# A change to a kernel

A Trainium2 kernel in Tile. Each change is traced through the code before it is run; then its result is given, and at the end why.

## The inputs

From the reference program:

~~~python
D_MODEL = 2048
BATCH = 1
SEQ = 256
DEPTH = 2
N_MIXERS = 2
N_ATTN_LAYERS = (DEPTH + N_MIXERS - 1) // N_MIXERS
N_RNN_LAYERS = DEPTH // N_MIXERS
GRID_W = 64
ROPE_THETA = 10000.0
HEAD_DIM = 128
N_Q_HEADS = D_MODEL // HEAD_DIM
N_KV_HEADS = 4
GQA_GROUP = N_Q_HEADS // N_KV_HEADS
Q_BLOCK = 128
ROPE_AXIS_DIM = HEAD_DIM // 2
ROPE_FREQS = ROPE_AXIS_DIM // 2
QKV_DIM = (N_Q_HEADS + 2 * N_KV_HEADS) * HEAD_DIM
D_RNN = D_MODEL
RNN_BLOCK_W = 256
RNN_BLOCKS = D_RNN // RNN_BLOCK_W
CONV_W = 4
CONV_LEFT = 2
CONV_RIGHT = CONV_W - 1 - CONV_LEFT
LRU_C = 8.0
D_FF = -(-8 * D_MODEL // (3 * 256)) * 256
EPS = 1e-6
kernel_name = "hybrid_axial_gqa_rglru_encoder"
_drawn_inputs = setup_inputs
def setup_inputs(seed: int = 0) -> dict:
    key = jax.random.key(seed)
    ks = jax.random.split(key, 24)
    f32 = jnp.float32
    def nrm(k, shape, fan_in):
        return jax.random.normal(k, shape, f32) * (fan_in ** -0.5)
    def small(k, shape, scale=0.01):
        return jax.random.normal(k, shape, f32) * scale
    u = jax.random.uniform(ks[15], (N_RNN_LAYERS, 2, D_RNN), f32, minval=0.9, maxval=0.999)
    s_lam = u ** (1.0 / LRU_C)
    rnn_lambda = jnp.log(s_lam) - jnp.log1p(-s_lam)
    return {
        "x": jax.random.normal(ks[0], (BATCH, SEQ, D_MODEL), f32),
        "norm_mix": 1.0 + small(ks[1], (DEPTH, D_MODEL), 0.02),
        "norm_ffn": 1.0 + small(ks[2], (DEPTH, D_MODEL), 0.02),
        "attn_w_qkv": nrm(ks[3], (N_ATTN_LAYERS, D_MODEL, QKV_DIM), D_MODEL),
        "attn_q_gain": 1.0 + small(ks[4], (N_ATTN_LAYERS, HEAD_DIM), 0.02),
        "attn_k_gain": 1.0 + small(ks[5], (N_ATTN_LAYERS, HEAD_DIM), 0.02),
        "attn_w_o": nrm(ks[6], (N_ATTN_LAYERS, N_Q_HEADS * HEAD_DIM, D_MODEL), N_Q_HEADS * HEAD_DIM),
        "rnn_w_in": nrm(ks[7], (N_RNN_LAYERS, D_MODEL, 2 * D_RNN), D_MODEL),
        "rnn_conv_w": nrm(ks[8], (N_RNN_LAYERS, CONV_W, D_RNN), CONV_W),
        "rnn_conv_b": small(ks[9], (N_RNN_LAYERS, D_RNN)),
        "rnn_w_a": nrm(ks[10], (N_RNN_LAYERS, 2, RNN_BLOCKS, RNN_BLOCK_W, RNN_BLOCK_W), RNN_BLOCK_W),
        "rnn_b_a": small(ks[11], (N_RNN_LAYERS, 2, D_RNN)),
        "rnn_w_i": nrm(ks[12], (N_RNN_LAYERS, 2, RNN_BLOCKS, RNN_BLOCK_W, RNN_BLOCK_W), RNN_BLOCK_W),
        "rnn_b_i": small(ks[13], (N_RNN_LAYERS, 2, D_RNN)),
        "rnn_lambda": rnn_lambda,
        "rnn_w_out": nrm(ks[14], (N_RNN_LAYERS, D_RNN, D_MODEL), D_RNN),
        "ffn_w_gate": nrm(ks[16], (DEPTH, D_MODEL, D_FF), D_MODEL),
        "ffn_w_up": nrm(ks[17], (DEPTH, D_MODEL, D_FF), D_MODEL),
        "ffn_w_down": nrm(ks[18], (DEPTH, D_FF, D_MODEL), D_FF),
    }
def setup_inputs(seed=0):
    import zlib
    import numpy as np
    out = dict(_drawn_inputs(seed))
    spreads = {}
    factors = {'norm_mix': 3.765,
     'norm_ffn': 2.669,
     'attn_q_gain': 8.0,
     'attn_k_gain': 8.0,
     'rnn_b_a': 44.938,
     'rnn_b_i': 32.626,
     'rnn_conv_b': 3.228}
    for name, (base, spread) in spreads.items():
        noise = np.random.default_rng([zlib.crc32(name.encode()), seed]).standard_normal(out[name].shape)
        drawn = base * np.exp(spread * noise) if base else spread * noise
        out[name] = __import__('jax').numpy.asarray(drawn.astype(out[name].dtype))
    for name, factor in factors.items():
        out[name] = (out[name] * factor).astype(out[name].dtype)
    return out
~~~

## The kernel

This version passes the check below.

~~~python
from contextlib import ExitStack
from functools import partial
import numpy as np
import concourse.bacc as bacc
import concourse.bass as bass
import concourse.tile as tile
from concourse import mybir
from concourse._compat import with_exitstack
from concourse.bass_utils import run_bass_kernel_spmd
F32 = mybir.dt.float32
F32R = mybir.dt.float32r
AF = mybir.ActivationFunctionType
ALU = mybir.AluOpType
AX = mybir.AxisListType
P = 128
S = 256
D = 2048
KT = D // P
NQ = 16
NKV = 4
GROUP = NQ // NKV
NBLK = 8
DFF = 5632
PARTS = [16, 14, 14]
HALF = 8
COMMON = {"ss", "sq", "nv", "nr", "rsq_t", "fg", "fu"}
EPS = 1e-6
LRU_C = 8.0
GRID_W = 64
GELU_C = 0.7978845608028654
PK = {}
_o = 0
for _n, _w in (
    ("norm_mix", 32), ("norm_ffn", 32), ("conv_w", 64), ("conv_b", 16),
    ("b_a", 32), ("b_i", 32), ("lam", 32), ("gains", 4),
):
    PK[_n] = _o
    _o += _w
PKW = _o
@with_exitstack
def trunk(ctx, tc, w, out):
    nc = tc.nc
    act, dve, pool, pe, sync = nc.scalar, nc.vector, nc.gpsimd, nc.tensor, nc.sync
    cst = ctx.enter_context(tc.tile_pool(name="cst", bufs=1))
    wp = ctx.enter_context(tc.tile_pool(name="wp", bufs=3))
    xp = ctx.enter_context(tc.tile_pool(name="xp", bufs=16))
    tp = ctx.enter_context(tc.tile_pool(name="tp", bufs=2))
    scope = [tp]
    ps_a = ctx.enter_context(tc.tile_pool(name="ps_a", bufs=4, space=bass.MemoryType.PSUM))
    ps_m = ctx.enter_context(tc.tile_pool(name="ps_m", bufs=4, space=bass.MemoryType.PSUM))
    uid = [0]
    def nm(s):
        uid[0] += 1
        return f"{s}_{uid[0]}"
    def tmp(tag, shape=(P, S), dt=F32, bufs=2):
        pl = tp if tag in COMMON else scope[-1]
        return pl.tile(list(shape), dt, tag=tag, name=nm(tag), bufs=bufs)
    def load_w(src, kt, pieces=1):
        parts = []
        for a in range(0, kt, HALF):
            n = min(HALF, kt - a)
            raw = wp.tile([P, HALF, P], F32, tag="raw", name=nm("raw"), bufs=6)
            hi = wp.tile([P, HALF, P], F32R, tag="hi", name=nm("hi"), bufs=5)
            lo = wp.tile([P, HALF, P], F32R, tag="lo", name=nm("lo"), bufs=5)
            for i in range(0, n, n // pieces):
                sl = slice(i, i + n // pieces)
                sync.dma_start(out=raw[:, sl, :], in_=src[:, a + i : a + sl.stop, :])
                act.copy(hi[:, sl, :], raw[:, sl, :])
                dve.tensor_tensor(lo[:, sl, :], raw[:, sl, :], hi[:, sl, :].bitcast(F32), ALU.subtract)
            parts += [(hi[:, i, :], lo[:, i, :]) for i in range(n)]
        return parts
    order = [(w["w_qkv"][h % 24], KT) for h in range(NQ, NQ + 24)]
    order += [(w["w_o"][j], KT) for j in range(KT)]
    def ffn_order(l):
        at = np.cumsum([0] + PARTS)
        units = [[(w[f"w_{m}{l}"][i], KT) for m in ("gate", "up")] for i in range(at[-1])]
        seq = units[: at[1]]
        for p, n in enumerate(PARTS):
            more = units[at[p + 1] : at[p + 2]] if p + 1 < len(PARTS) else []
            seq += more[:1] + [[(w[f"w_down{l}_{p}"][j], n) for j in range(KT)]] + more[1:]
        return sum(seq, [])
    order += ffn_order(0)
    for b in range(NBLK):
        order += [(w["w_in"][k + 2 * b + i], KT) for k in (0, KT) for i in range(2)]
    order += [(w["w_out"][j], KT) for j in range(KT)]
    order += ffn_order(1)
    loaded = []
    taken = [0]
    def chunk(ahead=1):
        n = taken[0]
        taken[0] += 1
        while len(loaded) < min(n + 1 + ahead, len(order)):
            loaded.append(load_w(*order[len(loaded)], pieces=1 if loaded else 2))
        got, loaded[n] = loaded[n], None
        return got
    clock = [0]
    waiting = []
    def later(delay, fn):
        waiting.append((clock[0] + delay, fn))
    def step():
        clock[0] += 1
        due = [i for i, (t, _) in enumerate(waiting) if t <= clock[0]]
        if due:
            waiting.pop(due[0])[1]()
    def flush():
        while waiting:
            waiting.pop(0)[1]()
    def new_acc():
        return ps_a.tile([P, 2 * S], F32, tag="acc", name=nm("acc"))
    def blocks(acc, wt, xs, k0, k1):
        for k in range(k0, k1):
            hi, lo = wt[k]
            pe.matmul(acc, hi, xs[k], start=(k == 0), stop=False)
            pe.matmul(acc[:, S:], lo, xs[k][:, :S], start=False, stop=(k == len(wt) - 1))
            step()
    def project(wt, xs):
        acc = new_acc()
        blocks(acc, wt, xs, 0, len(wt))
        return acc
    def project_sum(wt, xs):
        acc = new_acc()[:, :S]
        for k, (hi, lo) in enumerate(wt):
            pe.matmul(acc, hi, xs[k][:, :S], start=(k == 0), stop=False)
            pe.matmul(acc, hi, xs[k][:, S:], start=False, stop=False)
            pe.matmul(acc, lo, xs[k][:, :S], start=False, stop=(k == len(wt) - 1))
            step()
        return acc
    def evac(acc, tag):
        t = tmp(tag)
        act.copy(t, acc[:, S:])
        dve.tensor_tensor(t, acc[:, :S], t, ALU.add)
        return t
    def split(dst, src):
        dve.tensor_copy(dst[:, :S], src)
        dve.tensor_tensor(dst[:, S:], src, dst[:, :S].bitcast(F32), ALU.subtract)
    xq = [cst.tile([P, 4, S], F32, tag=f"x{k}", name=f"x{k}") for k in range(KT // 4)]
    x_sb = [xq[k // 4][:, k % 4, :] for k in range(KT)]
    pk = cst.tile([P, PKW], F32, tag="pk", name="pk")
    at = ctx.enter_context(ExitStack())
    ap = at.enter_context(tc.tile_pool(name="ap", bufs=2))
    scope.append(ap)
    cn = ap.tile([P, 2 * S + 2 * P], F32, tag="cn", name="cn", bufs=1)
    ones = cst.tile([P, P], F32, tag="ones", name="ones")
    eps_t = cst.tile([P, 1], F32, tag="eps", name="eps_t")
    act.dma_start(out=pk, in_=w["pk"])
    pool.memset(ones, 1.0)
    pool.memset(eps_t, EPS)
    rope_c, rope_s = cn[:, :S], cn[:, S : 2 * S]
    ident, perm = cn[:, 2 * S : 2 * S + P], cn[:, 2 * S + P :]
    def col(name, i):
        o = PK[name] + i
        return pk[:, o : o + 1]
    class Norm:
        def __init__(self, gname, gofs):
            self.g = (gname, gofs)
            self.xs = []
            self.ss = tmp("ss", bufs=1)
        def add(self, k):
            self.scale(k)
            self.square(k, pool)
        def scale(self, k):
            g = col(self.g[0], self.g[1] + k)
            t = xp.tile([P, 2 * S], F32R, tag="xg", name=nm("xg"), bufs=16)
            act.activation(t[:, :S], x_sb[k], AF.Copy, scale=g)
            dve.scalar_tensor_tensor(t[:, S:], x_sb[k], g, t[:, :S].bitcast(F32), ALU.mult, ALU.subtract)
            self.xs.append(t)
        def square(self, k, eng):
            sq = self.ss if k == 0 else tmp("sq", bufs=4)
            if eng is act:
                act.activation(sq, x_sb[k], AF.Square)
            else:
                eng.tensor_tensor(sq, x_sb[k], x_sb[k], ALU.mult)
            if k:
                pool.tensor_tensor(self.ss, self.ss, sq, ALU.add)
        def finish_later(self):
            later(5, self.finish)
        def finish(self):
            pst = ps_m.tile([P, 2 * S], F32, tag="pm", name=nm("pm"))
            pe.matmul(pst[:, :S], ones, self.ss, start=True, stop=True)
            self.v = tmp("nv", bufs=1)
            dve.tensor_scalar(self.v, pst[:, :S], 1.0 / D, EPS, ALU.mult, ALU.add)
            self.r = rsqrt(self.v, "nr")
    def rsqrt(v, tag):
        r = tmp(tag)
        t = tmp("rsq_t")
        table_act(t, v, AF.Ln)
        table_act(r, t, AF.Exp, scale=-0.5)
        dve.tensor_tensor(t, v, r, ALU.mult)
        dve.scalar_tensor_tensor(t, t, -0.5, r, ALU.mult, ALU.mult)
        dve.scalar_tensor_tensor(r, t, 1.5, r, ALU.add, ALU.mult)
        return r
    def add_residual(j, acc, norm):
        dve.tensor_tensor(x_sb[j], x_sb[j], acc[:, :S], ALU.add)
        dve.tensor_tensor(x_sb[j], x_sb[j], acc[:, S:], ALU.add)
        if norm is not None:
            norm.add(j)
    prev = [None]
    def table_op(i):
        if prev[0] is not None:
            tc.add_manual_dep(
                i.ins, prev[0].ins.name,
                mybir.DependencyInfo(mybir.DependencyClass.NoSync, mybir.DependencyReason.DATA),
                reason="activation tables",
            )
        prev[0] = i
    def table_act(*a, **k):
        table_op(act.activation(*a, **k))
    def ln_exp_tables():
        table_op(act.preload_act_table_set("natural_log_exp_and_others"))
    ln_exp_tables()
    n0 = Norm("norm_mix", 0)
    for i in range(4):
        sync.dma_start(out=xq[i], in_=w["x"][:, 4 * i : 4 * i + 4, :])
        if i == 0:
            first = chunk(0)
    for k in range(KT):
        n0.scale(k)
    for k in range(KT):
        n0.square(k, act if k % 2 else pool)
    act.dma_start(out=cn, in_=w["cn"])
    eb = ap.tile([P, S], F32, tag="eb", name="eb", bufs=1)
    def first_rms():
        n0.finish()
        dve.tensor_scalar(eb, n0.v, EPS, None, ALU.mult)
    acc0 = project(first, n0.xs)
    later(10, first_rms)
    rope = []
    for i, sc in ((0, float(P) ** -0.5), (2, 1.0)):
        c = ap.tile([P, S], F32, tag=f"rc{i}", name=f"rc{i}", bufs=1)
        s = ap.tile([P, S], F32, tag=f"rs{i}", name=f"rs{i}", bufs=1)
        dve.tensor_scalar(c, rope_c, col("gains", i), sc, ALU.mult, ALU.mult)
        dve.tensor_scalar(s, rope_s, col("gains", i + 1), sc, ALU.mult, ALU.mult)
        rope.append((c, s))
    def head_norm_rope(acc, tabs, dst, then=None, delay=6):
        c, s = tabs
        y = evac(acc, "hy")
        sq = tmp("hsq")
        act.activation(sq, y, AF.Square)
        a = tmp("ha")
        pool.tensor_tensor(a, y, c, ALU.mult)
        def stage():
            pst = ps_m.tile([P, 2 * S], F32, tag="pm", name=nm("pm"))
            pe.matmul(pst[:, :S], ones, sq, start=True, stop=True)
            pe.matmul(pst[:, S:], perm, y, start=True, stop=True)
            v = tmp("hv")
            dve.scalar_tensor_tensor(v, pst[:, :S], 1.0 / P, eb, ALU.mult, ALU.add)
            f = rsqrt(v, "hf")
            b = tmp("hb")
            dve.tensor_tensor(b, pst[:, S:], s, ALU.mult)
            pool.tensor_tensor(a, a, b, ALU.add)
            dve.tensor_tensor(dst, a, f, ALU.mult)
            if then:
                later(14, then)
        later(delay, stage)
    kT = [ap.tile([P, S], F32, tag=f"kT{h}", name=f"kT{h}", bufs=1) for h in range(NKV)]
    vt = [ap.tile([P, 2, P], F32, tag=f"vt{h}", name=f"vt{h}", bufs=1) for h in range(NKV)]
    for h in range(NKV):
        acc = project(chunk(), n0.xs) if h else acc0
        head_norm_rope(acc, rope[1], kT[h], delay=10 if h else 14)
    def value(h, acc):
        t = evac(acc, "hy")
        dve.tensor_tensor(t, t, n0.r, ALU.mult)
        def stage():
            pst = ps_m.tile([P, 2 * S], F32, tag="pm", name=nm("pm"))
            for a in range(2):
                pe.transpose(pst[:, a * P : (a + 1) * P], t[:, a * P : (a + 1) * P], ident)
            act.copy(vt[h][:].rearrange("p a d -> p (a d)"), pst[:, :S])
        later(9, stage)
    for h in range(NKV):
        value(h, project(chunk(), n0.xs))
    def attend(h, acc, dst):
        q = tmp("hq")
        g = h // GROUP
        def scores():
            sc = ps_m.tile([P, 2, S], F32, tag="pm", name=nm("pm"))
            for a in range(2):
                pe.matmul(sc[:, a, :], q[:, a * P : (a + 1) * P], kT[g], start=True, stop=True)
            mx = tmp("mx", (P, 2))
            dve.tensor_reduce(mx, sc, AX.X, ALU.max, negate=True)
            pr = tmp("pr", (P, 2, S))
            sm = tmp("sm", (P, 2))
            for a in range(2):
                table_act(pr[:, a, :], sc[:, a, :], AF.Exp, bias=mx[:, a : a + 1], accum_out=sm[:, a : a + 1])
            rs = tmp("rs", (P, 2))
            dve.reciprocal(rs, sm)
            for a in range(2):
                dve.tensor_scalar(pr[:, a, :], pr[:, a, :], rs[:, a : a + 1], None, ALU.mult)
            def turn():
                pt = ps_m.tile([P, 2, S], F32, tag="pm", name=nm("pm"))
                for b in range(2):
                    for a in range(2):
                        pe.transpose(pt[:, b, a * P : (a + 1) * P], pr[:, a, b * P : (b + 1) * P], ident)
                pT = tmp("pT", (P, 2, S))
                act.copy(pT, pt)
                def values():
                    po = ps_m.tile([P, 2 * S], F32, tag="pm", name=nm("pm"))
                    for b in range(2):
                        pe.matmul(po[:, :S], vt[g][:, b, :], pT[:, b, :], start=(b == 0), stop=(b == 1))
                    split(dst, po[:, :S])
                later(6, values)
            later(11, turn)
        head_norm_rope(acc, rope[0], q, scores)
    def act_tile():
        return xp.tile([P, 2 * S], F32R, tag="act", name=nm("act"), bufs=18)
    o_t = [act_tile() for _ in range(NQ)]
    for h in range(NQ):
        attend(h, project(chunk(h < NQ - 1), n0.xs), o_t[h])
    nf = Norm("norm_ffn", 0)
    head = [(new_acc(), chunk(1 - j)) for j in range(2)]
    for acc, wt in head:
        blocks(acc, wt, o_t, 0, 12)
    flush()
    at.close()
    scope.pop()
    for j in range(KT):
        if j < 2:
            acc, wt = head[j]
            blocks(acc, wt, o_t, 12, KT)
        else:
            acc = project(chunk(), o_t)
        add_residual(j, acc, nf)
    nf.finish_later()
    def ffn(l, norm, nxt):
        def unit(i):
            g = evac(project(chunk(), norm.xs), "fg")
            u = evac(project(chunk(), norm.xs), "fu")
            dve.tensor_tensor(g, g, norm.r, ALU.mult)
            pool.tensor_tensor(u, u, norm.r, ALU.mult)
            table_act(g, g, AF.Silu)
            dve.tensor_tensor(g, g, u, ALU.mult)
            h = act_tile()
            split(h, g)
            return h
        bounds = np.cumsum([0] + PARTS)
        hid = [unit(i) for i in range(PARTS[0])]
        for p, n in enumerate(PARTS):
            last = p == len(PARTS) - 1
            cur = hid
            hid = [] if last else [unit(bounds[p + 1])]
            for j in range(KT):
                acc = project(chunk(), cur)
                add_residual(j, acc, nxt if last else None)
                if last and nxt is None:
                    sync.dma_start(out=out[:, j, :], in_=x_sb[j])
            if not last:
                hid += [unit(i) for i in range(bounds[p + 1] + 1, bounds[p + 2])]
        if nxt is not None:
            nxt.finish_later()
    nr = Norm("norm_mix", KT)
    ffn(0, nf, nr)
    rt = ctx.enter_context(ExitStack())
    scope.append(rt.enter_context(tc.tile_pool(name="rp", bufs=2)))
    lam = pk[:, PK["lam"] : PK["lam"] + 32]
    cs = cst.tile([P, 32], F32, tag="cs", name="cs")
    ncs = cst.tile([P, 32], F32, tag="ncs", name="ncs")
    e, s, s2, q = (tmp(f"lr{i}", (P, 32), bufs=1) for i in range(4))
    dve.tensor_scalar(s, lam, -1.0, None, ALU.mult)
    dve.tensor_tensor(e, lam, s, ALU.max)
    table_act(e, e, AF.Exp, scale=-1.0)
    dve.tensor_scalar(s2, e, 2.0, None, ALU.add)
    dve.reciprocal(s2, s2)
    dve.tensor_tensor(e, e, s2, ALU.mult)
    dve.tensor_tensor(s2, e, e, ALU.mult)
    dve.tensor_scalar(q, s2, 2.0 / 15.0, 2.0 / 13.0, ALU.mult, ALU.add)
    for d in (11, 9, 7, 5, 3, 1):
        dve.tensor_tensor(q, q, s2, ALU.mult)
        dve.tensor_scalar(q, q, 2.0 / d, None, ALU.add)
    dve.tensor_tensor(q, q, e, ALU.mult)
    dve.scalar_tensor_tensor(q, s, 0.0, q, ALU.max, ALU.add)
    dve.tensor_scalar(cs, q, LRU_C, None, ALU.mult)
    dve.tensor_scalar(ncs, q, -LRU_C, None, ALU.mult)
    def conv_branch(ct):
        acc = project_sum(chunk(), nr.xs)
        b = tmp("cb", (P, S + 4))
        pool.memset(b[:, 0:2], 0.0)
        pool.memset(b[:, S + 2 : S + 4], 0.0)
        dve.tensor_tensor(b[:, 2 : S + 2], acc, nr.r, ALU.mult)
        xc = tmp("xc", bufs=4)
        act.activation(xc, b[:, 0:S], AF.Identity, bias=col("conv_b", ct), scale=col("conv_w", ct))
        for k in range(1, 4):
            dve.scalar_tensor_tensor(xc, b[:, k : k + S], col("conv_w", KT * k + ct), xc, ALU.mult, ALU.add)
        xs = tmp("xs", (P, 2 * S), F32R, bufs=3)
        split(xs, xc)
        return xc, xs
    def gelu_branch(ct):
        acc = project_sum(chunk(), nr.xs)
        y = tmp("fg")
        dve.tensor_tensor(y, acc, nr.r, ALU.mult)
        t = tmp("fu")
        pool.tensor_tensor(t, y, y, ALU.mult)
        pool.tensor_scalar(t, t, 0.044715, 1.0, ALU.mult, ALU.add)
        pool.tensor_tensor(t, t, y, ALU.mult)
        return y, t
    def load_gates(b, i):
        raw = tmp("graw", (P, HALF, P), bufs=1)
        hi = tmp("ghi", (P, HALF, P), F32R, bufs=1)
        lo = tmp("glo", (P, HALF, P), F32R, bufs=1)
        sync.dma_start(out=raw, in_=w["w_gates"][b, :, HALF * i : HALF * i + HALF, :])
        act.copy(hi, raw)
        pool.tensor_tensor(lo, raw, hi[:].bitcast(F32), ALU.subtract)
        return hi, lo
    class Block:
        def __init__(self, b):
            self.b = b
            self.gw = {}
            self.xcs, self.ys, self.gls = [], [], []
            self.gate, self.th, self.hs = {}, {}, {}
        def load(self, i):
            self.gw[i] = load_gates(self.b, i)
        def gelu(self):
            for y, t in self.ys:
                table_act(t, t, AF.Sigmoid, scale=2.0 * GELU_C)
                gl = tmp("gl")
                pool.tensor_tensor(gl, y, t, ALU.mult)
                self.gls.append(gl)
        def gates(self, g):
            b = self.b
            hi, lo = self.gw[g // 2]
            pst = ps_m.tile([P, 2 * S], F32, tag="pm", name=nm("pm"))
            for j in range(2):
                o = pst[:, j * S : (j + 1) * S]
                for k in range(2):
                    m = 4 * (g % 2) + 2 * k + j
                    x = self.xcs[k][1]
                    pe.matmul(o, hi[:, m, :], x[:, :S], start=(k == 0), stop=False)
                    pe.matmul(o, hi[:, m, :], x[:, S:], start=False, stop=False)
                    pe.matmul(o, lo[:, m, :], x[:, :S], start=False, stop=(k == 1))
            for j in range(2):
                bias = col("b_a" if g < 2 else "b_i", (g % 2) * KT + 2 * b + j)
                sg = tmp(f"sg{g}")
                table_act(sg, pst[:, j * S : (j + 1) * S], AF.Sigmoid, bias=bias)
                if g >= 2:
                    pool.tensor_tensor(sg, sg, self.xcs[j][0], ALU.mult)
                else:
                    self.th[g, j] = tmp("th", bufs=4)
                    c = g * KT + 2 * b + j
                    table_act(self.th[g, j], sg, AF.Tanh, scale=cs[:, c : c + 1])
                self.gate[g, j] = sg
        def decay(self, d, j):
            a, th, c = self.gate[d, j], self.th[d, j], d * KT + 2 * self.b + j
            table_act(a, a, AF.Exp, scale=ncs[:, c : c + 1])
            q = tmp("aq")
            pool.tensor_tensor(q, a, a, ALU.mult)
            dve.scalar_tensor_tensor(th, q, 1.0, th, ALU.add, ALU.mult)
        def scan(self, d, j):
            a, th = self.gate[d, j], self.th[d, j]
            table_act(th, th, AF.Sqrt)
            dve.tensor_tensor(th, th, self.gate[2 + d, j], ALU.mult)
            h = tmp("h")
            if d == 0:
                dve.tensor_tensor_scan(h, a, th, 0.0, ALU.mult, ALU.add)
            else:
                dve.tensor_tensor_scan(h[:, ::-1], a[:, ::-1], th[:, ::-1], 0.0, ALU.mult, ALU.add)
            self.hs[d] = h
            if d == 1:
                h = self.hs[0]
                pool.tensor_tensor(h, h, self.hs[1], ALU.add)
                pool.tensor_tensor(h, h, self.gls[j], ALU.mult)
                split(g_t[2 * self.b + j], h)
    g_t = [act_tile() for _ in range(KT)]
    units = [(d, j) for j in range(2) for d in range(2)]
    for b in range(NBLK):
        blk = Block(b)
        blk.xcs = [conv_branch(2 * b + i) for i in range(2)]
        blk.load(0)
        blk.ys = [gelu_branch(2 * b + i) for i in range(2)]
        tight = b == NBLK - 1
        at_ = (1, 2, 4, 14, 15, 16, 16, 16, 16, 18, 19, 20, 21) if tight else (1, 2, 5, 17, 20, 22, 24, 26, 28, 33, 38, 43, 48)
        work = [blk.gelu]
        work += [partial(blk.gates, g) for g in range(4)]
        work += [partial(blk.decay, *u) for u in units]
        work += [partial(blk.scan, *u) for u in units]
        for t, fn in zip(at_, work):
            later(t, fn)
        later(at_[2], partial(blk.load, 1))
    nf = Norm("norm_ffn", KT)
    head = [(new_acc(), chunk(1 - j)) for j in range(2)]
    for acc, wt in head:
        blocks(acc, wt, g_t, 0, KT - 2)
    flush()
    rt.close()
    scope.pop()
    for j in range(KT):
        if j < 2:
            acc, wt = head[j]
            blocks(acc, wt, g_t, KT - 2, KT)
        else:
            acc = project(chunk(), g_t)
        add_residual(j, acc, nf)
    nf.finish_later()
    ffn(1, nf, None)
def _tiles(a):
    k, n = a.shape
    return np.ascontiguousarray(a.reshape(k // P, P, n // P, P).transpose(2, 1, 0, 3))
def _feat(a):
    return a.reshape(-1, P).T
def _consts():
    f = np.float32
    nf = P // 4
    freqs = f(10000.0) ** (-np.arange(nf, dtype=f) / f(nf))
    p = np.arange(P)
    t = np.arange(S)
    axis, half, fr = p // 64, (p % 64) // 32, freqs[p % 32]
    pos = np.where(axis[:, None] == 0, (t // GRID_W)[None, :], (t % GRID_W)[None, :]).astype(f)
    ang = pos * fr[:, None]
    sgn = np.where(half == 0, f(-1.0), f(1.0))[:, None]
    eye = np.eye(P, dtype=f)
    return np.ascontiguousarray(np.concatenate([np.cos(ang), np.sin(ang) * sgn, eye, eye[p ^ 32]], 1).astype(f))
def kernel(**inp):
    inp = {k: np.asarray(v) for k, v in inp.items()}
    swap = np.arange(P) ^ 32
    gq, gk = inp["attn_q_gain"][0], inp["attn_k_gain"][0]
    pk = np.concatenate(
        [
            _feat(inp["norm_mix"]), _feat(inp["norm_ffn"]), _feat(inp["rnn_conv_w"][0]),
            _feat(inp["rnn_conv_b"][0]), _feat(inp["rnn_b_a"][0]), _feat(inp["rnn_b_i"][0]),
            _feat(inp["rnn_lambda"][0]), np.stack([gq, gq[swap], gk, gk[swap]], 1),
        ],
        1,
    )
    arr = {
        "x": np.ascontiguousarray(inp["x"][0].reshape(S, KT, P).transpose(2, 1, 0)),
        "pk": np.ascontiguousarray(pk),
        "cn": _consts(),
        "w_qkv": _tiles(inp["attn_w_qkv"][0]),
        "w_o": _tiles(inp["attn_w_o"][0]),
        "w_in": _tiles(inp["rnn_w_in"][0]),
        "w_out": _tiles(inp["rnn_w_out"][0]),
    }
    gates = np.concatenate([inp["rnn_w_a"][0], inp["rnn_w_i"][0]], 0)
    gates = gates.reshape(4, NBLK, 2, P, 2, P).transpose(1, 3, 0, 2, 4, 5)
    arr["w_gates"] = np.ascontiguousarray(gates).reshape(NBLK, P, 16, P)
    for l in range(2):
        arr[f"w_gate{l}"] = _tiles(inp["ffn_w_gate"][l])
        arr[f"w_up{l}"] = _tiles(inp["ffn_w_up"][l])
        r0 = 0
        for p, n in enumerate(PARTS):
            arr[f"w_down{l}_{p}"] = _tiles(inp["ffn_w_down"][l][r0 * P : (r0 + n) * P])
            r0 += n
    nc = bacc.Bacc("TRN2", target_bir_lowering=False, num_devices=1)
    w = {n: nc.dram_tensor(f"in_{n}_dram", a.shape, F32, kind="ExternalInput").ap() for n, a in arr.items()}
    out = nc.dram_tensor("out_0_dram", (P, KT, S), F32, kind="ExternalOutput").ap()
    with tile.TileContext(nc, schedule_with_timeline_sim=True) as tc:
        with tc.manual_schedule(engines={mybir.EngineType.PE}):
            trunk(tc, w, out)
    r = run_bass_kernel_spmd(nc, [{f"in_{n}_dram": a for n, a in arr.items()}], core_ids=[0])
    got = np.asarray(r.results[0]["out_0_dram"])
    return np.ascontiguousarray(got.transpose(2, 1, 0)).reshape(1, S, D)
~~~

## The check

Each version is built for the chip and then run in the instruction-level simulator with its race detector on. The run must end, and the outputs must be finite and agree with the reference within bounds. A version can fail by a data race, a semaphore race, a deadlock, NaN or inf, wrong values, a read of memory that it has not written, or a refusal by the build. The simulator fills memory that was never written with NaN and refuses most reads of bytes that still belong to an earlier tile. Tile gives a tile its slot at its first write; tiles of one tag take their slots in the order in which the code first writes them, while other ready work may be reordered; a deadlock over slots is found when the kernel is built.

## Change 1, to the kernel above

~~~diff
--- before.py
+++ after.py
@@ -28,6 +28,8 @@
 LRU_C = 8.0
 GRID_W = 64
 GELU_C = 0.7978845608028654
+WHEN = (20, 23, 24, 36, 39, 42, 46, 50, 54, 67, 68, 71, 74, 77)
+WHEN_LAST = (2, 4, 5, 14, 16, 20, 22, 24, 26, 33, 34, 36, 38, 40)
 PK = {}
 _o = 0
 for _n, _w in (
@@ -64,6 +66,9 @@
             lo = wp.tile([P, HALF, P], F32R, tag="lo", name=nm("lo"), bufs=5)
             for i in range(0, n, n // pieces):
                 sl = slice(i, i + n // pieces)
+                if pieces > 1:
+                    k = (a + i) // 4
+                    sync.dma_start(out=xq[k], in_=w["x"][:, 4 * k : 4 * k + 4, :])
                 sync.dma_start(out=raw[:, sl, :], in_=src[:, a + i : a + sl.stop, :])
                 act.copy(hi[:, sl, :], raw[:, sl, :])
                 dve.tensor_tensor(lo[:, sl, :], raw[:, sl, :], hi[:, sl, :].bitcast(F32), ALU.subtract)
@@ -80,8 +85,10 @@
             seq += more[:1] + [[(w[f"w_down{l}_{p}"][j], n) for j in range(KT)]] + more[1:]
         return sum(seq, [])
     order += ffn_order(0)
-    for b in range(NBLK):
-        order += [(w["w_in"][k + 2 * b + i], KT) for k in (0, KT) for i in range(2)]
+    for b in range(-1, NBLK):
+        xin = range(2 * b + 2, 2 * b + 4) if b + 1 < NBLK else []
+        yin = range(KT + 2 * b, KT + 2 * b + 2) if b >= 0 else []
+        order += [(w["w_in"][c], KT) for c in (*xin, *yin)]
     order += [(w["w_out"][j], KT) for j in range(KT)]
     order += ffn_order(1)
     loaded = []
@@ -173,7 +180,7 @@
             if k:
                 pool.tensor_tensor(self.ss, self.ss, sq, ALU.add)
         def finish_later(self):
-            later(5, self.finish)
+            later(10, self.finish)
         def finish(self):
             pst = ps_m.tile([P, 2 * S], F32, tag="pm", name=nm("pm"))
             pe.matmul(pst[:, :S], ones, self.ss, start=True, stop=True)
@@ -209,10 +216,7 @@
         table_op(act.preload_act_table_set("natural_log_exp_and_others"))
     ln_exp_tables()
     n0 = Norm("norm_mix", 0)
-    for i in range(4):
-        sync.dma_start(out=xq[i], in_=w["x"][:, 4 * i : 4 * i + 4, :])
-        if i == 0:
-            first = chunk(0)
+    first = chunk(0)
     for k in range(KT):
         n0.scale(k)
     for k in range(KT):
@@ -223,7 +227,7 @@
         n0.finish()
         dve.tensor_scalar(eb, n0.v, EPS, None, ALU.mult)
     acc0 = project(first, n0.xs)
-    later(10, first_rms)
+    later(20, first_rms)
     rope = []
     for i, sc in ((0, float(P) ** -0.5), (2, 1.0)):
         c = ap.tile([P, S], F32, tag=f"rc{i}", name=f"rc{i}", bufs=1)
@@ -256,7 +260,26 @@
     vt = [ap.tile([P, 2, P], F32, tag=f"vt{h}", name=f"vt{h}", bufs=1) for h in range(NKV)]
     for h in range(NKV):
         acc = project(chunk(), n0.xs) if h else acc0
-        head_norm_rope(acc, rope[1], kT[h], delay=10 if h else 14)
+        head_norm_rope(acc, rope[1], kT[h], delay=10 if h else 24)
+    lam = pk[:, PK["lam"] : PK["lam"] + 32]
+    cs = cst.tile([P, 32], F32, tag="cs", name="cs")
+    ncs = cst.tile([P, 32], F32, tag="ncs", name="ncs")
+    e, s, s2, q = (tmp(f"lr{i}", (P, 32), bufs=1) for i in range(4))
+    dve.tensor_scalar(s, lam, -1.0, None, ALU.mult)
+    dve.tensor_tensor(e, lam, s, ALU.max)
+    table_act(e, e, AF.Exp, scale=-1.0)
+    dve.tensor_scalar(s2, e, 2.0, None, ALU.add)
+    dve.reciprocal(s2, s2)
+    dve.tensor_tensor(e, e, s2, ALU.mult)
+    dve.tensor_tensor(s2, e, e, ALU.mult)
+    dve.tensor_scalar(q, s2, 2.0 / 15.0, 2.0 / 13.0, ALU.mult, ALU.add)
+    for d in (11, 9, 7, 5, 3, 1):
+        dve.tensor_tensor(q, q, s2, ALU.mult)
+        dve.tensor_scalar(q, q, 2.0 / d, None, ALU.add)
+    dve.tensor_tensor(q, q, e, ALU.mult)
+    dve.scalar_tensor_tensor(q, s, 0.0, q, ALU.max, ALU.add)
+    dve.tensor_scalar(cs, q, LRU_C, None, ALU.mult)
+    dve.tensor_scalar(ncs, q, -LRU_C, None, ALU.mult)
     def value(h, acc):
         t = evac(acc, "hy")
         dve.tensor_tensor(t, t, n0.r, ALU.mult)
@@ -321,15 +344,19 @@
         add_residual(j, acc, nf)
     nf.finish_later()
     def ffn(l, norm, nxt):
-        def unit(i):
+        def unit(i, last=False):
             g = evac(project(chunk(), norm.xs), "fg")
-            u = evac(project(chunk(), norm.xs), "fu")
             dve.tensor_tensor(g, g, norm.r, ALU.mult)
-            pool.tensor_tensor(u, u, norm.r, ALU.mult)
             table_act(g, g, AF.Silu)
-            dve.tensor_tensor(g, g, u, ALU.mult)
+            pool.tensor_tensor(g, g, norm.r, ALU.mult)
+            if last:
+                u = tmp("fu")
+                dve.tensor_tensor(u, project_sum(chunk(), norm.xs), g, ALU.mult)
+            else:
+                u = evac(project(chunk(), norm.xs), "fu")
+                dve.tensor_tensor(u, u, g, ALU.mult)
             h = act_tile()
-            split(h, g)
+            split(h, u)
             return h
         bounds = np.cumsum([0] + PARTS)
         hid = [unit(i) for i in range(PARTS[0])]
@@ -338,37 +365,22 @@
             cur = hid
             hid = [] if last else [unit(bounds[p + 1])]
             for j in range(KT):
-                acc = project(chunk(), cur)
-                add_residual(j, acc, nxt if last else None)
+                if last and j == KT - 1:
+                    dve.tensor_tensor(x_sb[j], x_sb[j], project_sum(chunk(), cur), ALU.add)
+                    if nxt is not None:
+                        nxt.add(j)
+                else:
+                    add_residual(j, project(chunk(), cur), nxt if last else None)
                 if last and nxt is None:
                     sync.dma_start(out=out[:, j, :], in_=x_sb[j])
             if not last:
-                hid += [unit(i) for i in range(bounds[p + 1] + 1, bounds[p + 2])]
+                hid += [unit(i, i == DFF // P - 1) for i in range(bounds[p + 1] + 1, bounds[p + 2])]
         if nxt is not None:
             nxt.finish_later()
     nr = Norm("norm_mix", KT)
     ffn(0, nf, nr)
     rt = ctx.enter_context(ExitStack())
     scope.append(rt.enter_context(tc.tile_pool(name="rp", bufs=2)))
-    lam = pk[:, PK["lam"] : PK["lam"] + 32]
-    cs = cst.tile([P, 32], F32, tag="cs", name="cs")
-    ncs = cst.tile([P, 32], F32, tag="ncs", name="ncs")
-    e, s, s2, q = (tmp(f"lr{i}", (P, 32), bufs=1) for i in range(4))
-    dve.tensor_scalar(s, lam, -1.0, None, ALU.mult)
-    dve.tensor_tensor(e, lam, s, ALU.max)
-    table_act(e, e, AF.Exp, scale=-1.0)
-    dve.tensor_scalar(s2, e, 2.0, None, ALU.add)
-    dve.reciprocal(s2, s2)
-    dve.tensor_tensor(e, e, s2, ALU.mult)
-    dve.tensor_tensor(s2, e, e, ALU.mult)
-    dve.tensor_scalar(q, s2, 2.0 / 15.0, 2.0 / 13.0, ALU.mult, ALU.add)
-    for d in (11, 9, 7, 5, 3, 1):
-        dve.tensor_tensor(q, q, s2, ALU.mult)
-        dve.tensor_scalar(q, q, 2.0 / d, None, ALU.add)
-    dve.tensor_tensor(q, q, e, ALU.mult)
-    dve.scalar_tensor_tensor(q, s, 0.0, q, ALU.max, ALU.add)
-    dve.tensor_scalar(cs, q, LRU_C, None, ALU.mult)
-    dve.tensor_scalar(ncs, q, -LRU_C, None, ALU.mult)
     def conv_branch(ct):
         acc = project_sum(chunk(), nr.xs)
         b = tmp("cb", (P, S + 4))
@@ -379,7 +391,7 @@
         act.activation(xc, b[:, 0:S], AF.Identity, bias=col("conv_b", ct), scale=col("conv_w", ct))
         for k in range(1, 4):
             dve.scalar_tensor_tensor(xc, b[:, k : k + S], col("conv_w", KT * k + ct), xc, ALU.mult, ALU.add)
-        xs = tmp("xs", (P, 2 * S), F32R, bufs=3)
+        xs = tmp("xs", (P, 2 * S), F32R, bufs=4)
         split(xs, xc)
         return xc, xs
     def gelu_branch(ct):
@@ -409,8 +421,9 @@
             self.gw[i] = load_gates(self.b, i)
         def gelu(self):
             for y, t in self.ys:
-                table_act(t, t, AF.Sigmoid, scale=2.0 * GELU_C)
+                table_act(t, t, AF.Tanh, scale=GELU_C)
                 gl = tmp("gl")
+                pool.tensor_scalar(t, t, 0.5, 0.5, ALU.mult, ALU.add)
                 pool.tensor_tensor(gl, y, t, ALU.mult)
                 self.gls.append(gl)
         def gates(self, g):
@@ -459,20 +472,23 @@
                 split(g_t[2 * self.b + j], h)
     g_t = [act_tile() for _ in range(KT)]
     units = [(d, j) for j in range(2) for d in range(2)]
-    for b in range(NBLK):
-        blk = Block(b)
-        blk.xcs = [conv_branch(2 * b + i) for i in range(2)]
-        blk.load(0)
-        blk.ys = [gelu_branch(2 * b + i) for i in range(2)]
-        tight = b == NBLK - 1
-        at_ = (1, 2, 4, 14, 15, 16, 16, 16, 16, 18, 19, 20, 21) if tight else (1, 2, 5, 17, 20, 22, 24, 26, 28, 33, 38, 43, 48)
-        work = [blk.gelu]
-        work += [partial(blk.gates, g) for g in range(4)]
-        work += [partial(blk.decay, *u) for u in units]
-        work += [partial(blk.scan, *u) for u in units]
-        for t, fn in zip(at_, work):
-            later(t, fn)
-        later(at_[2], partial(blk.load, 1))
+    blk = nxt = None
+    for b in range(-1, NBLK):
+        blk, nxt = nxt, Block(b + 1) if b + 1 < NBLK else None
+        if blk:
+            when = WHEN if nxt else WHEN_LAST
+            work = [partial(blk.gates, 0), partial(blk.gates, 1), partial(blk.load, 1)]
+            work += [partial(blk.gates, 2), partial(blk.gates, 3)]
+            work += [partial(blk.decay, *u) for u in units]
+            work += [blk.gelu]
+            work += [partial(blk.scan, *u) for u in units]
+            for t, fn in zip(when, work):
+                later(t, fn)
+        if nxt:
+            nxt.xcs = [conv_branch(2 * b + 2 + i) for i in range(2)]
+            later(WHEN[4] - 2 * KT if blk else 0, partial(nxt.load, 0))
+        if blk:
+            blk.ys = [gelu_branch(2 * b + i) for i in range(2)]
     nf = Norm("norm_ffn", KT)
     head = [(new_acc(), chunk(1 - j)) for j in range(2)]
     for acc, wt in head:
~~~

### Trace

1. The diff, hunk by hunk.
 - `WHEN`, `WHEN_LAST`: 14 delays each.
 - `load_w`: with `pieces > 1` it also loads `xq[k]`.
 - `order`: `w_in` tiles shifted by one block.
 - `finish_later`: 5 becomes 10. `first_rms`: 10 becomes 20. Head 0 delay: 14 becomes 24.
 - The `x` DMA loop is replaced by `first = chunk(0)`.
 - The `lam`/`cs`/`ncs` block moves, so tags `lr0..3` go from pool `rp` to `ap`.
 - `unit`: multiplications reordered, with `project_sum` for the last unit.
 - The down projection's last column uses `project_sum`.
 - `xs`: 3 buffers become 4.
 - `gelu`: Tanh instead of Sigmoid.
 - The RNN block loop is software-pipelined. Tags `sg0..3`, `th`, `gl`, `h`, `xs`, `xc`, `fg`, `fu`, `graw/ghi/glo` are rescheduled.

2. Are all four `xq` tiles written before `n0.scale`? Only the first load has `pieces=2`. Its values are a=0,8 and i=0,4, so `k = (a + i) // 4` gives 0,1,2,3. `xq` is bound before `chunk(0)` is called. Every quarter is written once, ahead of its readers.

3. Start-up delays. `project(first)` takes 16 steps, so `first_rms` is due at clock 36 and head 0's stage at 40. Head 1's stage is appended at 32 and due at 42. `eb` is written at 36, before the stage at 40 reads it. Tag `hy` has two slots: y0 at 16, y1 at 32, y2 at 48. y0 is last read at 40, before y2. `n0.r` exists long before `value`.

4. Moved lambda block. `scope[-1]` is `ap` there, and `pk` is already loaded. `cs` and `ncs` sit in `cst`, which outlives `ap`. The rebound names `s` and `q` are local in `head_norm_rope`, `attend` and `decay`, so no closure picks them up.

5. Space in bytes per partition, padding to 32.
 - `cst`: 16384 + 992 + 512 + 32 + 256 = 18176.
 - `wp`: 24576 + 20480 + 20480 = 65536.
 - `xp`: 32768 + 36864 = 69632.
 - `tp`: 1024 + 4096 + 1024 + 4 x 2048 = 14336.
 - `rp`: cb 2112, xc 4096, xs 8192, gate weights 12288, gl 2048, sg 8192, th 4096, aq 2048, h 2048 = 45120.
 The sum is 212800. The Trainium skill's SBUF page gives about 208 KiB usable, which is 212992. It fits narrowly, and only because `lr` left `rp`. The margin is thin, but the printed figures hold.

6. FFN values. The old result is silu(g·r)·(u·r); the new one is (silu(g·r)·r)·u, the same product. `i == DFF // P - 1` is i = 43, reached in `range(31, 44)`. `project_sum` adds hi·xhi, hi·xlo and lo·xhi into one 256-column half, with the start flag only on the first matmul. `norm.r` is set at step 10 of a 16-step projection, before it is read.

7. GELU: sigmoid(2z) = 0.5·tanh(z) + 0.5, so `scale=GELU_C` with 0.5, 0.5 matches. `pool.tensor_scalar` is on SBUF data, which is legal.

8. `order` against calls. At b=-1 the loop takes w_in 0,1. At b=0 it takes 2,3 then 16,17. At b=7 it takes only 30,31. The loop calls `conv_branch(2b+2..)` and then `gelu_branch(2b..)`, in that same sequence. `gelu_branch` reads `KT + 2b`, so the columns agree.

9. Steps per iteration. For b=0..6, two `conv_branch` calls take 32 steps and two `gelu_branch` calls take 32, so 64 in all. With `WHEN`, block b's gates run at steps 20, 23, 36 and 39, and its decays at 42 to 54. `gelu` at 67 falls at step 3 of the next iteration, and the scans at 68, 71, 74, 77 fall at its steps 4, 7, 10, 13.

10. Middle trip, b=3. The `sg0` tiles are written at step 20, and block 2's last scan was at step 13, so both `sg0` slots are free. `th` has four slots and the same margin. The `xs` tiles of block 4 are written at 16 and 32 while block 3's two are still live. That needs four slots, and four are given. `fg`/`fu` of block 3 are written at 48 and 64, read at 67, and rewritten at 112. The `load(0)` due at step 39 collides with `gates(3)`; `due[0]` runs the gates first, so `load(0)` comes at 40. Middle trips close.

11. Last trip, b=7, uses `WHEN_LAST`: gates 0 at step 2, gates 1 at 4, gelu at 33, scans from 34. Block 6 used `WHEN`, so its `gelu` is due at step 3 of this trip and its scans at 4, 7, 10, 13. Does gates 0 of block 7 therefore come ahead of block 6's scans? `step` pops only items with `t <= clock[0]`. At step 2 no block 6 item is due, so `gates(0)` of block 7 is written first.

12. What does `gates(0)` need? `sg = tmp(f"sg{g}")` has the default `bufs=2`. Block 6 wrote `sg0` for j=0 and j=1, which fill both slots. They are kept in `self.gate[0, j]`, and `scan(0, j)` reads them: `a, th = self.gate[d, j], ...` then `dve.tensor_tensor_scan(h, a, th, ...)`. The slot for block 7's first `sg0` is free only after block 6's `scan(0, 0)`, written at step 4 or later. `th` has the same shortage: block 6 holds all four until its scans.

13. Could Tile move block 6's scan ahead of the new `sg0` write? The scan needs `table_act(th, th, AF.Sqrt)`. `table_op` gives each table instruction a manual dependency on `prev[0]`. In written order the chain is Sigmoid of block 7 `sg0` (step 2), Tanh of block 7 `th`, then block 6 `gelu` Tanh (step 3), then block 6 Sqrt (step 4). So the Sqrt may not be scheduled before that Sigmoid.

14. The cycle: Sigmoid(7, sg0, j=0) waits for the slot of `sg0`(6, j=0). That slot waits for block 6's `tensor_tensor_scan`. The scan waits for Sqrt(6). The Sqrt waits, through the table chain, for Sigmoid(7, sg0). All four links are fixed by the code. The old schedule ended every scan at step 48 of a 64-step block, so it never overlapped the tight last block.

15. Weighing. Steps 2 to 10 close, the space sum with a thin margin. The cycle in step 14 does not depend on timing, since the chain and the two-slot tag force it. A slot deadlock is found at the build, before any value is computed. The forecast is a deadlock between block 6's scans and block 7's first gates.

Verdict before the run: it deadlocks (chance of passing: 4 in 100).

### Result

The version deadlocked.

~~~text
DeadlockException: Deadlock detected!
Tile sg0_2342_13034 (needed by I-13035, InstActivation from kernel.py::214) is waiting for a slot of tag 'sg0' of pool 'rp' (bufs=2); all of that tag's slots are held by sg0_2288_12725, sg0_2290_12729.
Tile fg_2366_13181 (needed by I-13182, InstTensorTensor from kernel.py::400) is waiting for a slot of tag 'fg' of pool 'tp' (bufs=2); all of that tag's slots are held by fg_2321_12921, fg_2332_12996.
Tile hi_2406_13409 (needed by I-13412, InstTensorCopy from kernel.py::73) is waiting for a slot of tag 'hi' of pool 'wp' (bufs=5); all of that tag's slots are held by hi_2372_13194, hi_2384_13273, hi_2387_13279, hi_2400_13397, hi_2403_13403.
Tile raw_2432_13567 (needed by I-13570, InstDMACopy from kernel.py::72) is waiting for a slot of tag 'raw' of pool 'wp' (bufs=6); all of that tag's slots are held by raw_2405_13408, raw_2408_13414, raw_2414_13461, raw_2417_13467, raw_2423_13514, raw_2426_13520.
If the tiles on a line above must be live at the same time, raise bufs= for their tag or give some of them another tag.
  line 559, in kernel: with tile.TileContext(nc, schedule_with_timeline_sim=True) as tc:
~~~

## Trying a fix

Step 14 found this: `sg0_2342_13034` is block 7's first gate tile, and `sg0_2288_12725` and `sg0_2290_12729` are block 6's two. `WHEN_LAST` must put gates 0 after block 6's last scan, step 13; extra `sg0` slots would exceed step 5's thin margin.

~~~diff
--- before.py
+++ after.py
@@ -30,5 +30,5 @@
 GELU_C = 0.7978845608028654
 WHEN = (20, 23, 24, 36, 39, 42, 46, 50, 54, 67, 68, 71, 74, 77)
-WHEN_LAST = (2, 4, 5, 14, 16, 20, 22, 24, 26, 33, 34, 36, 38, 40)
+WHEN_LAST = (14, 16, 17, 20, 21, 22, 23, 24, 26, 33, 34, 36, 38, 40)
 PK = {}
 _o = 0
~~~

Block 6's Sqrts at steps 4 to 13 now precede block 7's first Sigmoid in the table chain, so both `sg0` slots and all `th` slots come free. `load(1)` stays between gates 1 and 2, `gelu` stays at 33 after `blk.ys` is set, and no space is added. The last item, at 40, still precedes `flush`. The remaining risk is a second fault that the deadlock hid, in the start-up loads or the tight space; it weighs little. Chance of passing: 88 in 100.

The patched version passed the check.

The run confirms that moving the last block's gates past the earlier scans cures the fault; the patched version was not run on a chip. "must put gates 0 after block 6's last scan, step 13" is too strong: by count, the `sg0` readers come at 4 and 10, so step 11 would do for gates 0, and step 14 for gates 1. The patch gives up the overlap of those gates with block 6's `gelu` and scans.

## Why change 1 failed

When all slots of a tag are held, the first write of another tile of that tag can go ahead only if all readers of at least one held tile can be scheduled without waiting for that write. Here `table_op` makes written order binding, and the pipelined loop wrote the next block's Sigmoid before the old scans' Sqrt. Before the change, the last block's gates were registered only after its own 64 steps, past the previous block's scans.

On a chip. The build stops while the instructions are being ordered, so no program exists and nothing reaches a chip.

The trace in hindsight. The forecast was right, and steps 11 to 14 decided it. The byte sum of step 5 recounts to 212800 against about 208 KiB, and the trip times of step 9 recount as well. One step is false in its wording, step 14: "ended every scan at step 48 of a 64-step block". The old scans of every block but the last were due at 33, 38, 43 and 48 steps after that block's projections had finished, so in the following trip. Those of the last block were due at 18 to 21 and were written at 20 to 23, since `step` runs one item a step and four decays were due at 16. The conclusion drawn there still stands, because the old last block registered its gates only after trip 7's 64 steps. The `th` shortage of step 12 is part of the same fault; in the patched version it is gone, since block 6's last scan is at 13 and `gates(0)` at 14.

To carry over. When a loop is software-pipelined with delay tables and one trip uses a different table, place the previous trip's leftover work on that trip's step count. Check that, for each write that needs a slot of a fixed-`bufs` tag, the readers that must free that slot can be scheduled without waiting for that write. A reader written later may still be moved ahead, unless a dependency, such as a manual chain, puts it behind the write.
